# A change to a kernel

A Trainium2 kernel in raw Bass. Each change is traced through the code before it is run; then its result is given, and at the end why.

## The inputs

From the reference program:

~~~python
D_MODEL = 1024
BATCH = 1
SEQ = 256
DEPTH = 2
N_EVEN = (DEPTH + 1) // 2
N_ODD = DEPTH // 2
A_WIDTH = D_MODEL // 2
A_GROUP = 128
A_GROUPS = A_WIDTH // A_GROUP
A_CHUNK = 128
LN_EPS = 1e-5
B_WIDTH = D_MODEL // 2
B_HEAD = 64
B_HEADS = B_WIDTH // B_HEAD
LORA_W = 64
LORA_A = 64
LORA_G = 128
GN_EPS = 64e-5
SHIFT_W = 3 * B_WIDTH + LORA_W + LORA_A + LORA_G
EVEN_IN = 2 * A_WIDTH + SHIFT_W
C_HEAD = 64
C_HEADS = D_MODEL // C_HEAD
C_PATTERNS = ((128, 1), (512, 4), (2048, 16))
Q_BLOCK = 128
NEG_INF = -1e30
D_FF = 2816
CONV_WIDTH = 3
RMS_EPS = 1e-6
N_EVEN_2 = (DEPTH + 1) // 2
N_ODD_2 = DEPTH // 2
N_SUB = 3
FFN_RES = 0.5
D_FF_2 = ((8 * D_MODEL // 3 + 127) // 128) * 128
POOL_WINDOWS = (2, 4, 8, 16)
POOL_GROUPS = len(POOL_WINDOWS)
POOL_DIM = D_MODEL // 2
POOL_GROUP_DIM = POOL_DIM // POOL_GROUPS
D_SSM = D_MODEL
SSD_HEADDIM = 64
SSD_HEADS = D_SSM // SSD_HEADDIM
SSD_GROUPS = 2
D_STATE = 128
CONV_K = 4
CONV_DIM = D_SSM + 2 * SSD_GROUPS * D_STATE
def setup_inputs(seed=0):
    out = dict(first_inputs(seed))
    for name, value in second_inputs(seed + 1).items():
        if name != "x":
            out[name + "_2"] = value
    for name, value in third_inputs(seed + 2).items():
        if name != "x":
            out[name + "_3"] = value
    return out
def setup_inputs(seed=0):
    import zlib
    import numpy as np
    out = dict(_drawn_inputs(seed))
    spreads = {}
    factors = {'ev_ln_g': 5.213,
     'ev_ln_b': 4.75,
     'ev_b_s': 3.521,
     'ev_w2': 6.523,
     'ev_a0': 2.914,
     'ev_k_k': 8.0,
     'ev_k_a': 6.025,
     'ev_gn_g': 6.441,
     'ev_gn_b': 5.47,
     'od_norm': 8.0,
     'pool_scale_2': 5.388,
     'ssd_conv_b_2': 6.823,
     'ssd_d_2': 6.97,
     'ssd_norm_g_2': 3.486,
     'mla_q_norm_g_2': 8.0,
     'mla_kv_norm_g_2': 7.605,
     'gla_out_norm_3': 3.205,
     'conv_b_3': 4.033}
    for name, (base, spread) in spreads.items():
        noise = np.random.default_rng([zlib.crc32(name.encode()), seed]).standard_normal(out[name].shape)
        drawn = base * np.exp(spread * noise) if base else spread * noise
        out[name] = jnp.asarray(drawn.astype(out[name].dtype))
    for name, factor in factors.items():
        out[name] = (out[name] * factor).astype(out[name].dtype)
    return out
~~~

## The kernel

This version passes the check below. Parts that the changes do not touch are left out, as marked.

~~~python
from contextlib import ExitStack
import numpy as np
import concourse.bass as bass
from concourse import mybir
F32 = mybir.dt.float32
F32R = mybir.dt.float32r
I32 = mybir.dt.int32
ALU = mybir.AluOpType
ACT = mybir.ActivationFunctionType
P = 128
T = 256
NCH = T // P
D = 1024
KD = D // P
# ... lines 15 to 19 left out
HALF_E = float(np.exp(-0.5))
STREAM = [
    ("ev_in", "A", 11), ("ev_out", "B", 4), ("ffn0", "F", 33),
    ("qkv", "A", 12), ("od_out", "B", 4), ("ffn1", "F", 33),
    ("ffn2", "F", 33), ("ab_in", "A", 13), ("ab_out", "B", 6), ("ffn3", "F", 33),
# ... lines 25 to 31 stand in the diff
    BASE[_n] = UNITS
    UNITS += _c
VECS = [
    ("ev_norm", 8), ("ev_ln_g", 4), ("ev_ln_b", 4), ("ev_mu", 14), ("ev_a0", 4), ("ev_k_k", 4), ("ev_k_a", 4),
    ("ev_r_k", 4), ("ev_gn_g", 4), ("ev_gn_b", 4), ("ff_norm0", 8), ("ff_norm1", 8), ("od_norm", 8),
    ("final_norm", 8),
    ("norm_g_2", 48), ("mod_b_2", 144), ("pool_scale_2", 4), ("ssd_conv_w_2", 48), ("ssd_conv_b_2", 12),
    ("ssd_d_2", 8), ("ssd_norm_g_2", 8), ("mla_q_norm_g_2", 6), ("mla_kv_norm_g_2", 2), ("final_norm_g_2", 8),
# ... lines 40 to 49 left out
CONSTS = [("tri", 256), ("ident", 128), ("ones", 128), ("blk64", 128), ("eps", 4)]
CCOL = {}
_v = 0
for _n, _c in CONSTS:
# ... lines 54 to 60 stand in the diff
    c[:, 0:128], c[:, 128:256] = s <= t, s < t
    c[:, CCOL["ident"]:CCOL["ident"] + P] = np.eye(P)
    c[:, CCOL["ones"]:CCOL["ones"] + P] = 1
    c[:, CCOL["blk64"]:CCOL["blk64"] + P] = (s // 64) == (t // 64)
    for e, j in EPS_COL.items():
        c[:, CCOL["eps"] + j] = e
# ... lines 67 to 75 left out
    bias = np.where(many > 0, np.log(np.maximum(many, 1)) * 8.0, -1e30)
    out["dil"] = np.concatenate([bias[:P, :P], bias[P:]], 1)
    bias = np.where(d >= 0, 0.0, -1e30)
# ... lines 79 to 88 left out
    out["ssd"] = np.concatenate([np.tile(cnt, (P, 1)), sel.reshape(P, -1)], 1)
# ... lines 90 to 99 left out
class Steps:
# ... lines 101 to 107 left out
    def at(self, name):
        return self.known[name] if self.known is not None else 1
def three_blocks(nc, dram, out, counts):
    S = Steps(counts)
    stack = ExitStack()
    with stack:
        def sb(name, shape, dt=F32):
            return stack.enter_context(nc.sbuf_tensor(name, shape, dt))
        def sem(name):
            return stack.enter_context(nc.semaphore(name))
        ring = sb("ring", [P, SLOTS, UNIT])
        w_hi = sb("w_hi", [P, SLOTS, UNIT], F32R)
        w_lo = sb("w_lo", [P, SLOTS, UNIT], F32R)
        x = sb("x", [P, KD, T])
# ... lines 122 to 127 stand in the diff
        const = sb("const", [P, NCONST])
        mod = sb("mod", [P, 144])
        modg = sb("modg", [P, 48])
        modr = sb("modr", [P, 48])
        mixed_size = 21504
        below = sb("below_mix", [P, 768])
        with ExitStack() as over:
# ... lines 135 to 138 left out
            g_hi = over.enter_context(nc.sbuf_tensor("g_hi", [P, KF, T], F32R))
            g_lo = over.enter_context(nc.sbuf_tensor("g_lo", [P, KF, T], F32R))
        with ExitStack() as over:
            over.enter_context(nc.sbuf_tensor("below", [P, mixed_size - 8 * T], F32))
            e_hi = over.enter_context(nc.sbuf_tensor("e_hi", [P, 4, T], F32R))
            e_lo = over.enter_context(nc.sbuf_tensor("e_lo", [P, 4, T], F32R))
        with ExitStack() as over:
            p_hi = over.enter_context(nc.sbuf_tensor("p_hi", [P, KD, T], F32R))
            over.enter_context(nc.sbuf_tensor("below_a", [P, T], F32))
            a_hi = over.enter_context(nc.sbuf_tensor("a_hi", [P, 4, T], F32R))
            a_lo = over.enter_context(nc.sbuf_tensor("a_lo", [P, 4, T], F32R))
            over.enter_context(nc.sbuf_tensor("below_p", [P, 10752 - 17 * T], F32))
            p_lo = over.enter_context(nc.sbuf_tensor("p_lo", [P, KD, T], F32R))
        with ExitStack() as over:
            over.enter_context(nc.sbuf_tensor("below_o", [P, 9728], F32))
            o_hi = over.enter_context(nc.sbuf_tensor("o_hi", [P, KD, T], F32R))
            o_lo = over.enter_context(nc.sbuf_tensor("o_lo", [P, KD, T], F32R))
        with ExitStack() as over:
            over.enter_context(nc.sbuf_tensor("below_n", [P, 17408], F32))
# ... lines 158 to 162 left out
        ps = [stack.enter_context(nc.psum_tensor(f"ps{i}", [P, 512], F32)) for i in range(8)]
# ... lines 164 to 175 left out
        def after(name):
            return steps[name.split(":")[0]], S.at(name)
        def step(name):
            S.mark(name)
            return steps[name.split(":")[0]], 1
# ... lines 181 to 184 left out
        def V(name, j=0, n=1):
            return vec[:, VCOL[name] + j:VCOL[name] + j + n]
# ... lines 187 to 198 left out
        ones, ident, blk64, tri = C("ones"), C("ident"), C("blk64"), C("tri", 256)
        eps_at = {e: const[:, CCOL["eps"] + j:CCOL["eps"] + j + 1] for e, j in EPS_COL.items()}
# ... lines 201 to 210 left out
        def hi(act, n, i=0):
            if not isinstance(i, int) or n < UNITS:
# ... lines 213 to 215 left out
                act.activation(w_hi[:, n % SLOTS], ring[:, n % SLOTS], ACT.Copy).then_inc(hi_ready, 1)
# ... lines 217 to 233 left out
        def a_unit(pe, n, bank, i=0, blocks=2, ks=KD, parts=None, mid=None):
            pe.wait_ge(lo_ready[n % SLOTS], n // SLOTS + 1 + i)
            s = n % SLOTS
            if parts:
                for k in range(ks):
                    pe.wait_ge(*after(f"act:{parts}.hi{k}"))
                    for b in range(2):
                        c, o = (2 * k + b) * P, ps[bank][:, b * T:(b + 1) * T]
                        pe.matmul(o, w_hi[:, s, c:c + P], h_hi[:, k], start=b == 0 and k == 0, stop=False,
                                  skip_group_check=True)
                        pe.matmul(o, w_lo[:, s, c:c + P], h_hi[:, k], start=False, stop=False, skip_group_check=True)
                for k in range(ks):
                    if k % 2 == 0:
                        pe.wait_ge(*after(f"dve:{parts}.lo{k // 2}"))
                    for b in range(2):
                        c, o = (2 * k + b) * P, ps[bank][:, b * T:(b + 1) * T]
                        done = pe.matmul(o, w_hi[:, s, c:c + P], h_lo[:, k], start=False, stop=b == 1 and k == ks - 1,
                                         skip_group_check=True)
# ... lines 252 to 273 left out
        def b_unit(pe, n, i, a_hi, a_lo, first, last, tag=None, far=False, banks=(2, 3, 4, 5), mid=None):
# ... lines 275 to 280 left out
            for kk, b in tiles:
# ... lines 282 to 284 left out
                done = product(pe, down_block(b, far, banks), (w_hi[:, s, c:c + P], w_lo[:, s, c:c + P]), a_hi(kk), a_lo(kk),
                               first and kk == 0 and (b % 2 == 0 or far and b == 7), last and kk == 1 and b % 2 == 1,
                               skip_group_check=True)
# ... lines 288 to 290 left out
        def norm_act(act, tag, src, kb, size, eps, ready, shift=None, dst=0, split=True, between=None):
# ... lines 292 to 297 left out
        def square_tiles(tag, kb):
            return [(0, 2), (2, 2), (4, 2), (6, 1), (7, 1)] if tag in STAGES else [(k, 2) for k in range(0, kb, 2)]
        def norm_act_squares(act, tag, src, kb, eps, ready, dst=0):
            for q, (k, n) in enumerate(square_tiles(tag, kb)):
                for w in ready(q):
                    act.wait_ge(*w)
                act.activation(hf[:, dst + k:dst + k + n], src[:, k:k + n], ACT.Square).then_inc(*step(f"act:{tag}.sq{q}"))
                if q == 0:
# ... lines 306 to 311 stand in the diff
            for k in range(kb):
                act.wait_ge(*after(f"dve:{tag}.h{k}"))
                src, dest = hf[:, dst + k], h_hi[:, dst + k]
# ... lines 315 to 323 stand in the diff
                                   ALU.add).then_inc(*step(f"pool:{tag}.pair{q}"))
        def keep_warm(pe, n, bank=1):
            for _ in range(n):
                pe.matmul(ps[bank][:, 0:T], ones, tri, start=True, stop=True)
        def norm_pe(pe, tag, kb, dst=0):
            if tag not in STAGES:
                norm_pe_sums(pe, tag, kb, dst)
# ... lines 331 to 336 stand in the diff
                    done = pe.matmul(sums[:, c:c + 1], hf[:, k, c * P:(c + 1) * P], ones[:, 0:1],
                                     start=k == 0 and c == 0, stop=k == 4 and c == 1, skip_group_check=True)
                if k == 0:
                    keep_warm(pe, 1, warm)
            done.then_inc(*step(f"pe:{tag}.ss"))
# ... lines 342 to 347 stand in the diff
                if k % 2 == 0:
                    pe.wait_ge(*after(f"act:{tag}.sq{k // 2}"))
                for c in range(NCH):
                    done = pe.matmul(ps[sums][:, c:c + 1], hf[:, dst + k, c * P:(c + 1) * P], ones[:, 0:1],
                                     start=k == 0 and c == 0, stop=k == kb - 1 and c == 1, skip_group_check=True)
            done.then_inc(*step(f"pe:{tag}.ss"))
        def norm_pe_over(pe, tag):
            over = norm_banks(tag)[1]
            pe.wait_ge(*after(f"dve:{tag}.rstd"))
            for c in range(NCH):
                done = pe.matmul(ps[over][:, c * P:(c + 1) * P], rtok[:, c:c + 1].broadcast_to([P, P]), ident,
                                 start=True, stop=True)
            done.then_inc(*step(f"pe:{tag}.over"))
        def norm_dve(dve, tag, src, kb, gain, shift=None, dst=0, split=True, to=None):
            norm_dve_root(dve, tag)
# ... lines 363 to 369 stand in the diff
            for k in range(kb):
                dve.scalar_tensor_tensor(out=hf[:, dst + k] if to is None else to[:, k], in0=src[:, k],
                                         scalar=gain(k), in1=rstd_over, op0=ALU.mult,
                                         op1=ALU.mult).then_inc(*step(f"dve:{tag}.h{k}"))
            for q in range(kb // 2 if split else 0):
                dve.wait_ge(*after(f"act:{tag}.hi{2 * q + 1}"))
                k = dst + 2 * q
                if shift is None:
                    done = dve.tensor_tensor(h_lo[:, k:k + 2], hf[:, k:k + 2], h_hi[:, k:k + 2], ALU.subtract)
                else:
                    for j in range(2):
                        done = dve.scalar_tensor_tensor(out=h_lo[:, k + j], in0=hf[:, k + j], scalar=shift(k + j),
                                                        in1=h_hi[:, k + j], op0=ALU.add, op1=ALU.subtract)
# ... lines 383 to 388 stand in the diff
                far = tag.startswith("ffn")
                dve.wait_ge(*(after(f"pe:{tag}.b{q}") if q < 3 + far else (unit_done, last_unit + 1)))
                banks = DOWN_BANKS.get(tag, (2, 3, 4, 5))
                for b in range(k, k + n):
                    o = down_block(b, far, banks)
                    if factor is None and n == 1:
                        done = dve.tensor_tensor(x[:, b], o, x[:, b], ALU.add)
# ... lines 396 to 401 left out
                done.then_inc(*step(f"dve:{tag}.res{q}"))
            if between is not None:
                lo_half(dve, between, 1)
        def b_stage_pe(pe, name, waits, tag, shift=0, begin=0):
# ... lines 406 to 450 left out
        def a_stage_act(act, name, off, ch, tok=None, by_token=0, half_last=False, behind={}):
            b = BASE[name]
            def one(n, i):
                act.wait_ge(unit_done, n + 1 + i * 3)
                act.activation(mix[:, bass.ds(off + (n - b) * 512 + i * 1536, 512)], ps[(n - b) % 3][:],
                               ACT.Copy).then_inc(z_free, 1)
                hi(act, n + SLOTS, i)
            groups(act, name, 0, ch - half_last, one)
            if half_last:
                n = b + ch - 1
                act.wait_ge(unit_done, n + 1)
                act.activation(mix[:, off + (ch - 1) * 512:off + (ch - 1) * 512 + T], ps[(n - b) % 3][:, 0:T],
                               ACT.Copy).then_inc(z_free, 1)
                hi(act, n + SLOTS)
            for l in range(ch, ch + by_token):
                act.wait_ge(unit_done, b + l + 1)
                act.activation(tok(l - ch), ps[l % 3][:].rearrange("p (c n) -> p c n", c=2),
                               ACT.Copy).then_inc(z_free, 1)
# ... lines 469 to 478 left out
        FFN_TURNS = 9
# ... lines 480 to 485 left out
        def mod_dve(dve, name, j, turn, i):
# ... lines 487 to 492 left out
            if j == each - 1:
                dve.wait_ge(m_done, u + 1 + i * each)
                c, n = 2 * (u + 1 - each), 2 * each
                dve.tensor_tensor(mod[:, bass.ds(c + i * n, n)], m_sum[:, 0:n],
                                  vec[:, bass.ds(VCOL["mod_b_2"] + c + i * n, n)], ALU.add).then_inc(m_part, 1)
                dve.wait_ge(m_part, MOD_TURN[name][0] + turn + 1 + i)
        MOD_GAINS = {"ffn1": (0, (0,)), "ffn2": (0, (1, 2)), "ffn3": (1, (0,)), "ffn4": (1, (1, 2))}
        def mod_gains(dve, name):
# ... lines 501 to 508 stand in the diff
        def ffn_order(eng, name, up, down):
            b = BASE[name]
            up(0, b, 0), up(1, b + 1, 0)
# ... lines 512 to 536 left out
        def ffn_act(act, name):
            f = int(name[3:])
            conv = name in conv_ffns
            def up(m, n, i):
                e = m % 2
                act.wait_ge(unit_done, n + 1 + i * 3)
                if conv:
# ... lines 544 to 547 left out
                    for half in range(2):
                        done = act.activation(acc[:, e, half], ps[e][:, half * T:(half + 1) * T], ACT.Identity,
                                              scale=vat("fcw" + name[3:], 88 + 22 * half + m + i * 2),
                                              bias=vat("fcb" + name[3:], 22 * half + m + i * 2))
# ... lines 552 to 562 left out
                act.activation(dst, gf[:, e], ACT.Copy).then_inc(ghi_done, 1)
                if m == KF - 1:
                    hi(act, n + SLOTS)
                if m == 1 and name in ("ffn0", "ffn3"):
                    act.wait_ge(load_sem("c"), 16 if name == "ffn0" else 32)
# ... lines 568 to 572 left out
        def ffn_dve(dve, name):
            f = int(name[3:])
            conv = name in conv_ffns
            def up(m, n, i):
                e = m % 2
                if conv:
# ... lines 579 to 581 left out
                    for half in range(2):
                        dve.scalar_tensor_tensor(out=acc[:, e, half, 1:T], in0=zs[:, e, half, 0:T - 1],
                                                 scalar=vat("fcw" + name[3:], 44 + 22 * half + m + i * 2),
                                                 in1=acc[:, e, half, 1:T], op0=ALU.mult,
                                                 op1=ALU.add).then_inc(taps_done, 1)
                    for half in range(2):
                        dve.wait_ge(taps_done, k + half + 1 + i * 8)
                        dve.scalar_tensor_tensor(out=acc[:, e, half, 2:T], in0=zs[:, e, half, 0:T - 2],
                                                 scalar=vat("fcw" + name[3:], 22 * half + m + i * 2),
                                                 in1=acc[:, e, half, 2:T], op0=ALU.mult,
                                                 op1=ALU.add).then_inc(taps_done, 1)
# ... lines 593 to 603 left out
                if name in dve_alone:
                    dve.wait_ge(ghi_done, 22 * f + m + 1 + i * 2)
                    dst, src = (g_lo[:, m], g_hi[:, m]) if isinstance(i, int) else (g_lo[:, m + 2 * i], g_hi[:, m + 2 * i])
                    dve.tensor_tensor(dst, gf[:, e], src, ALU.subtract).then_inc(glo_done, 1)
                if name in MOD_FIRST and m % 2 < MOD_EACH[name]:
                    if not isinstance(i, int):
                        mod_dve(dve, name, m % 2, 1, i)
                    elif m in (2, 3):
                        if m == 2 and name in ("ffn0", "ffn3"):
                            dve.wait_ge(*after(f"act:{name}.c"))
                        mod_dve(dve, name, m % 2, 0, 0)
# ... lines 615 to 620 stand in the diff
        def ffn_pool(pool, name):
            f = int(name[3:])
            def up(m, n, i):
                pool.wait_ge(ghi_done, 22 * f + m + 1 + i * 2)
                dst, src = (g_lo[:, m], g_hi[:, m]) if isinstance(i, int) else (g_lo[:, m + 2 * i], g_hi[:, m + 2 * i])
                pool.tensor_tensor(dst, gf[:, m % 2], src, ALU.subtract).then_inc(glo_done, 1)
# ... lines 627 to 687 left out
        def ev_act_loads(act):
            s = load_sem("ev")
# ... lines 690 to 696 left out
            act.dma_start(gb_rel[32:33], dram["const"][0:1, CCOL["ones"]:CCOL["ones"] + 8]).then_inc(load_sem("rel"), 16)
            act.dma_start(ev_rows[0:1], dram["ev_rows"].rearrange("(a p) n -> a p n", a=1)).then_inc(s, 16)
        def ev_pool(pool):
            pool.wait_ge(load_sem("ev"), 96)
# ... lines 701 to 711 left out
        def ev_pe_early(pe):
            raw, pm = ev_raw, ev_pm
            for l in range(EV_UNITS):
# ... lines 715 to 719 left out
                if l == 5:
                    pe.wait_ge(*after("act:ev.sq"))
# ... lines 722 to 725 left out
                    pe.wait_ge(load_sem("ev"), 96)
# ... lines 727 to 765 left out
        def ev_pe(pe):
# ... lines 767 to 827 left out
            for h in range(0, 8, 2):
                pe.matmul(bank(7, 4, 64)[:, h // 2], ev_m4[1][:, h, 1], ev_v[:, 1, 64 * h:64 * h + 64], start=h == 0, stop=False,
                          skip_group_check=True)
# ... lines 831 to 854 left out
            for h in range(1, 8, 2):
                pe.matmul(bank(6, 4, 64)[:, h // 2], ev_m4[1][:, h, 1], ev_v[:, 1, 64 * h:64 * h + 64], start=h == 1, stop=False,
                          skip_group_check=True)
# ... lines 858 to 877 left out
            for h in range(8):
                r = ev_rows_of(h)
                pe.matmul(bank(7, 4, P)[r, h // 2], ev_z[r, h // 2], ev_ar[r, h // 2, 1, 0], start=h < 2, stop=False,
                          skip_group_check=True)
# ... lines 882 to 908 left out
        def ev_pe_corrections(pe, c, at):
            for h in range(8):
                done = pe.matmul(bank(at, 4, P)[ev_rows_of(h), h // 2], ev_u[:, h], ev_m4[c][:, h, 2], start=False, stop=h > 5,
                                 skip_group_check=True)
# ... lines 913 to 955 left out
        def ev_act_early(act):
            raw, pm = ev_raw, ev_pm
            for l in range(EV_UNITS):
# ... lines 959 to 973 left out
                if l == 5:
                    act.wait_ge(*after("pe:ev.var"))
                    act.activation(rms[:], ps[7][:, 0:T], ACT.Sqrt, scale=1.0 / 512,
                                   bias=eps_at[1e-5]).then_inc(*step("act:ev.std"))
# ... lines 978 to 989 left out
                if l == 8:
# ... lines 991 to 994 left out
                    for b in range(4):
                        done = act.activation(ev_e1[:, b].rearrange("p c e t -> p (c e t)"), ps[3 + b][:], ACT.Exp,
                                              scale=-HALF_E)
# ... lines 998 to 1008 left out
        def ev_act(act):
# ... lines 1010 to 1044 left out
            act.activation(hroot[:, 0], ps[0][:, 0:16], ACT.Sqrt, scale=1.0 / 64,
                           bias=eps_at[64e-5]).then_inc(*step("act:ev.oroot"))
# ... lines 1047 to 1050 left out
        def ev_dve_early(dve):
            raw, pm = ev_raw, ev_pm
            for l in range(EV_UNITS):
# ... lines 1054 to 1058 left out
                if 3 <= l < 10:
                    for b in ORDER[2 * l - 6:2 * l - 4]:
                        dve.wait_ge(*after(f"act:ev.p{b}"))
                        dve.scalar_tensor_tensor(out=pm[:, b, 1:T], in0=raw[:, raw_of[b], 0:T - 1], scalar=V("ev_mu", b),
                                                 in1=pm[:, b, 1:T], op0=ALU.mult, op1=ALU.add).then_inc(*step(f"dve:ev.p{b}"))
                if l == 5:
# ... lines 1065 to 1069 left out
                    dve.reciprocal(rstd[:], rms[:]).then_inc(*step("dve:ev.lrstd"))
                    dve.wait_ge(*after("dve:ev.lrstd"))
                    dve.tensor_tensor(ev_xc, ev_xc, by_block(rstd[:], 4), ALU.mult).then_inc(*step("dve:ev.v1"))
# ... lines 1073 to 1077 left out
                if l == 7:
# ... lines 1079 to 1083 left out
                    dve.tensor_tensor(pm[:, 4:8], pm[:, 4:8], hf[:, 4:8], ALU.mult).then_inc(*step("dve:ev.k"))
                if l == 8:
# ... lines 1086 to 1094 left out
                    dve.reciprocal(hroot[:, 1], hroot[:, 0]).then_inc(*step("dve:ev.krs"))
# ... lines 1096 to 1111 left out
        def ev_dve(dve):
# ... lines 1113 to 1132 left out
            for m in range(16):
# ... lines 1134 to 1139 left out
                dve.tensor_tensor(ev_m4[m // 8][:, m % 8].rearrange("p (f e) t -> p f e t", f=2),
                                  bank(6 + m % 2, 2, 2, P), tri2.unsqueeze(1).broadcast_to([P, 2, 2, P]), ALU.mult).then_inc(*step(f"dve:ev.m4_{m}"))
# ... lines 1142 to 1154 left out
            for l in range(6):
# ... lines 1156 to 1168 left out
                if l == 3:
                    for b in range(4):
                        done = dve.tensor_scalar(ev_bonus[:, b], ev_bonus[:, b], V("ev_gn_b", b), None, ALU.add)
                    done.then_inc(*step("dve:ev.shift"))
# ... lines 1173 to 1190 left out
            dve.reciprocal(hroot[:, 1], hroot[:, 0]).then_inc(*step("dve:ev.ors"))
            dve.wait_ge(*after("pe:ev.oover"))
            for j in range(2):
# ... lines 1194 to 1199 left out
                if j == 0:
                    dve.wait_ge(*after("dve:ev.shift"))
                dve.tensor_tensor(ev_oc[:, s], ev_oc[:, s], ev_bonus[:, s], ALU.add).then_inc(*step(f"dve:ev.ob{j}"))
# ... lines 1203 to 1216 left out
        norm_of = {
            "ev": (lambda k: V("ev_norm", k), None, None),
            "ffn0": (lambda k: V("ff_norm0", k), None, None),
            "dil": (lambda k: V("od_norm", k), None, None),
            "ffn1": (lambda k: V("ff_norm1", k), None, None),
            "ffn2": (gain_of(0, 0), shift_of(0, 0), factor_of(0, 0)),
            "ssd": (gain_of(0, 1), shift_of(0, 1), factor_of(0, 1)),
            "ffn3": (gain_of(0, 2), shift_of(0, 2), factor_of(0, 2)),
# ... lines 1225 to 1234 stand in the diff
        for a, b in (("ev", "ev_out"), ("dil", "od_out"), ("ssd", "ab_out"), ("mla", "mla_o"), ("gla", "mix_out")):
            if b in BASE:
                last_unit[a] = BASE[b] + count[b] - 1
        mixers = {
            "pe": {}, "act": {}, "dve": {}, "pool": {},
        }
        def source_ready(i):
# ... lines 1242 to 1248 stand in the diff
            b_stage_pe(pe, "ev_out", [None, None, "dve:ev.yblo0", "dve:ev.yblo1"], "ev", begin=2)
        def ev_all_act(act):
            ev_act_early(act)
# ... lines 1252 to 1267 left out
        def att_pe_step(pe, a, k):
            t, n = a["tag"], a["heads"] // 2
            if k < n:
# ... lines 1271 to 1274 left out
                last = len(terms[0]) - 1
# ... lines 1276 to 1307 left out
        def att_act_step(act, a, k):
# ... lines 1309 to 1327 left out
            if m >= 0 and m % 2 == 1:
                j = m // 2
                act.wait_ge(*after(f"pe:{t}.o{m}"))
                act.activation(a["to"][0][:, 2 * j:2 * j + 2], bank(6 + j % 2, 2, T), ACT.Copy).then_inc(*step(f"act:{t}.hi{j}"))
# ... lines 1332 to 1334 left out
        def att_dve_step(dve, a, k, between=None):
            t, n = a["tag"], a["heads"] // 2
            if k < n:
# ... lines 1338 to 1340 left out
                for h in (2 * k, 2 * k + 1):
                    for c in range(NCH):
                        done = dve.tensor_tensor_reduce(out=att_rows(a, h, c), in0=scores_of(a, h)[c], in1=a["bias"](h, c),
                                                        scale=1.0, scalar=-3e38, op0=ALU.add, op1=ALU.max,
# ... lines 1345 to 1352 left out
            if 0 <= m < n:
                pair = slice(2 * m, 2 * m + 2)
                dve.wait_ge(*after(f"act:{t}.e{m}"))
                dve.reciprocal(a["st"][:, 3, pair], a["st"][:, 2, pair]).then_inc(*step(f"dve:{t}.r{m}"))
# ... lines 1357 to 1366 left out
                dve.tensor_tensor(a["to"][1][:, 2 * j:2 * j + 2], bank(6 + j % 2, 2, T), a["to"][0][:, 2 * j:2 * j + 2],
                                  ALU.subtract).then_inc(*step(f"dve:{t}.lo{j}"))
# ... lines 1369 to 1378 left out
        dil = {
# ... lines 1380 to 1390 left out
        def dil_pe(pe):
# ... lines 1392 to 1409 left out
            for l in range(4):
                if l < 3:
                    att(12 + l)
                pe.wait_ge(*after(f"dve:dil.att.lo{l}"))
# ... lines 1414 to 1417 left out
        def dil_act(act):
            b = BASE["qkv"]
            act.dma_start(dl_bias, dram["c_dil"]).then_inc(load_sem("dil"), 16)
            for l, (what, j) in enumerate(DIL_ORDER):
# ... lines 1422 to 1426 left out
                else:
                    to = dl_q if what == "q" else dl_k
# ... lines 1429 to 1440 left out
                    dve.wait_ge(load_sem("dil"), 16)
# ... lines 1442 to 1456 left out
        mla = {
            "tag": "mla.att", "heads": 16, "scale": float(1 / np.sqrt(96)),
            "terms": lambda h: [(head_rows(ml_q, h), head_rows(ml_k, h)),
                                (ml_q[32 * (h % 4):32 * (h % 4) + 32, 8 + h // 4],
                                 ml_in[32 * (h % 4):32 * (h % 4) + 32, 8])],
            "v": lambda h, s: ml_v[:, s, 64 * h:64 * h + 64],
# ... lines 1463 to 1471 left out
        def mla_pe(pe):
# ... lines 1473 to 1479 left out
            def turned():
                pe.wait_ge(z_free, z + ML_R + 2)
                pe.wait_ge(load_sem("mla"), 32)
                for j in range(5):
                    src = ml_in[:, 8] if j == 4 else ml_q[:, 8 + j]
                    done = pe.matmul(bank(2 + j // 2, 2, T)[:, j % 2], ml_rot, src, start=True, stop=True)
                done.then_inc(*step("pe:mla.rot"))
            def values():
                n = b + ML_V
                for w in ("act:mla.kv.hi1", "dve:mla.kv.lo0"):
                    pe.wait_ge(*after(w))
                pe.wait_ge(lo_ready[n % SLOTS], n // SLOTS + 1)
                for c in range(NCH):
                    for half in range(2):
                        o = ps[4 + 2 * c + half][:]
                        for kk in range(2):
                            t = slice(c * P, (c + 1) * P)
                            e = kk * D + half * 512
                            wh, wl = w_hi[:, n % SLOTS, e:e + 512], w_lo[:, n % SLOTS, e:e + 512]
                            pe.matmul(o, e_hi[:, kk, t], wh, start=kk == 0, stop=False)
                            pe.matmul(o, e_lo[:, kk, t], wh, start=False, stop=False)
                            done = pe.matmul(o, e_hi[:, kk, t], wl, start=False, stop=kk == 1)
                done.then_inc(unit_done, 1)
# ... lines 1503 to 1533 left out
        def mla_act(act):
# ... lines 1535 to 1537 left out
            def squares(tag, j, dst):
                act.wait_ge(z_free, z + (1 if tag == "mla.kv" else 2 + j))
                src = ml_kv_in if tag == "mla.kv" else ml_q_in[:, 2 * j:2 * j + 2]
# ... lines 1541 to 1545 left out
            for l in range(13):
# ... lines 1547 to 1573 left out
                else:
                    j = 2 * l if l < 4 else 8 + 2 * (l - ML_R) if l < ML_N else 2 * (l - ML_N)
                    to = ml_in if l < 4 else ml_q
# ... lines 1577 to 1603 left out
            dve.wait_ge(load_sem("mla"), 32)
# ... lines 1605 to 1672 left out
            pool.wait_ge(load_sem("ssd"), 32)
# ... lines 1674 to 1762 left out
            pe.wait_ge(load_sem("ssd"), 32)
# ... lines 1764 to 1835 left out
        def ssd_act(act):
            s = load_sem("ssd")
            act.dma_start(sd_const, dram["c_ssd"]).then_inc(s, 16)
            act.dma_start(sd_pw, dram["pool_w"].rearrange("p (g n) -> p g n", g=4)).then_inc(s, 16)
            for l in range(count["ab_in"]):
# ... lines 1841 to 1862 left out
                if 0 <= l - 1 < CONV_UNITS:
                    act.wait_ge(z_free, zbase["ab_in"] + l)
                    for j, k in conv_blocks(l - 1):
                        done = act.activation(sd_cb[:, k], sd_raw[:, j], ACT.Identity, scale=V("ssd_conv_w_2", 36 + k),
                                              bias=V("ssd_conv_b_2", k))
# ... lines 1868 to 1882 left out
            for p in range(8):
# ... lines 1884 to 1886 left out
                for e in range(2):
                    for c in range(NCH):
                        done = act.activation(sd_dm[p % 2][:, e, c], bank((p + 1) % 2, 2, NCH, P)[:, e, c], ACT.Relu, scale=-1.0,
                                              bias=sd_acs[:, c, 2 * p + e:2 * p + e + 1])
# ... lines 1891 to 1907 left out
            act.activation(hroot[:, 0, 0:4], ps[1][:, 0:4], ACT.Sqrt, scale=1.0 / 512,
                           bias=eps_at[1e-6]).then_inc(*step("act:ssd.grms"))
# ... lines 1910 to 2045 left out
        def gla_pe(pe):
            g = BASE["gla_in"]
            def forget():
                pe.wait_ge(load_sem("gla"), 48)
# ... lines 2050 to 2054 left out
            def sums():
# ... lines 2056 to 2101 left out
            def over():
# ... lines 2103 to 2135 left out
        def gla_act(act):
            g = BASE["gla_in"]
            s = load_sem("gla")
# ... lines 2139 to 2143 left out
            act.dma_start(gl_bt, shifted).then_inc(load_sem("bias"), 16)
            def tok(l):
                return gl_va[:, :, T * l:T * l + T] if l < 4 else gl_vb[:, :, T * (l - 4):T * (l - 4) + T]
            def forget():
# ... lines 2148 to 2152 left out
                act.activation(gl_tmp, gl_tmp, ACT.Exp, scale=-1.0).then_inc(*step("act:gla.exp"))
                act.wait_ge(*after("act:gla.exp"))
                act.activation(gl_tmp, gl_tmp, ACT.Ln, bias=1.0).then_inc(*step("act:gla.ln"))
            def decays():
# ... lines 2157 to 2160 left out
                act.activation(gl_f, ps[4][:, 0:4], ACT.Exp, scale=-1 / 16).then_inc(*step("act:gla.e"))
            def inner():
                act.wait_ge(*after("pe:gla.kT"))
                act.activation(gl_kt, bank(5, 4, P), ACT.Copy).then_inc(*step("act:gla.kT"))
# ... lines 2165 to 2173 left out
            def squares():
                act.activation(root[:, 2:3], eps_at[1e-6], ACT.Sqrt)
                for h in range(4):
                    act.wait_ge(*after(f"pe:gla.o{h}"))
                    act.activation(hf[:, 2 * h:2 * h + 2], bank(2 + h, 2, T), ACT.Square).then_inc(*step(f"act:gla.gsq{h}"))
            def rms_():
                act.wait_ge(*after("pe:gla.gss"))
                act.activation(hroot[:, 0, 0:8], ps[6][:, 0:8], ACT.Sqrt, scale=1 / 256,
                               bias=eps_at[1e-6]).then_inc(*step("act:gla.grms"))
            def high():
                for h in range(4):
                    act.wait_ge(*after(f"dve:gla.hn{h}"))
                    act.activation(p_hi[:, 2 * h:2 * h + 2], gl_r[:, 2 * h:2 * h + 2], ACT.Copy).then_inc(*step(f"act:gla.ghi{h}"))
# ... lines 2187 to 2204 left out
            for q in range(4):
                act.wait_ge(*after(f"dve:gla.mx{q}"))
                p = (2 * q + 4) % KD
                act.activation(h_hi[:, p:p + 2], gl_mixed[:, 2 * q:2 * q + 2],
                               ACT.Copy).then_inc(*step(f"act:gla.mhi{q}"))
            hi(act, BASE["br_moba"] + 1 + SLOTS)
            b_stage_act(act, "mix_out", owed=1)
        def gla_dve(dve):
# ... lines 2213 to 2218 left out
            def softplus():
                dve.wait_ge(*after("dve:gla.neg"))
                dve.wait_ge(*after("act:gla.ln"))
                dve.tensor_tensor(gl_sp, gl_sp, gl_tmp, ALU.add).then_inc(*step("dve:gla.sp"))
# ... lines 2223 to 2227 left out
            def masked():
                dve.wait_ge(*after("pe:gla.at"))
# ... lines 2230 to 2242 left out
            def roots():
                dve.wait_ge(*after("act:gla.grms"))
                dve.reciprocal(hroot[:, 1, 0:8], hroot[:, 0, 0:8]).then_inc(*step("dve:gla.grs"))
# ... lines 2246 to 2255 left out
                    s = slice(2 * h, 2 * h + 2)
                    dve.wait_ge(*after(f"act:gla.ghi{h}"))
                    dve.tensor_tensor(p_lo[:, s], gl_r[:, s], p_hi[:, s], ALU.subtract).then_inc(*step(f"dve:gla.glo{h}"))
            before = {6: negative, 7: softplus, 10: decayed, 11: masked, 14: gated, 15: roots, 16: scaled, 18: low}
# ... lines 2260 to 2265 stand in the diff
                    att_dve_step(dve, moba, l - GL_ATT)
                lo(dve, g + l + SLOTS)
            b_stage_dve(dve, "br_gla", owed=1)
# ... lines 2269 to 2278 left out
            for q in range(4):
# ... lines 2280 to 2283 left out
                dve.tensor_tensor(gl_mixed[:, s], gl_mixed[:, s], gl_gb[:, s], ALU.add).then_inc(*step(f"dve:gla.mx{q}"))
# ... lines 2285 to 2292 left out
        with nc.Block() as block:
            @block.sync
            def _(sp):
                sp.dma_start(x[:], dram["x"].rearrange("p (k t) -> p k t", k=KD)).then_inc(x_in, 16)
# ... lines 2297 to 2317 left out
                at = SLOTS
                for s in MOD_FIRST:
                    b, each = BASE[s], MOD_EACH[s]
                    if s in ("ffn0", "ffn3"):
                        units(at, b + 5)
                        at = b + 5
                        sp.wait_ge(*after("dve:ev.res4" if s == "ffn0" else "dve:ssd.res4"))
# ... lines 2325 to 2337 left out
                                sp.wait_ge(m_done, MOD_FIRST[s] + j + 1 + i * each)
                                mod_unit(s, j, 1, i)
                    at = b + 8 + 3 * (FFN_TURNS - 1)
                units(at, UNITS)
# ... lines 2342 to 2348 stand in the diff
                sp.dma_start(out, src[:].rearrange("p k t -> p (k t)")).then_inc(stored, 16)
                sp.wait_ge(stored, 16)
            @block.tensor
            def _(pe):
                pe.wait_ge(const_in, 16)
                for i, s in enumerate(STAGES):
                    norm_pe(pe, s, KD)
# ... lines 2356 to 2360 left out
            def _(act):
                act.wait_ge(const_in, 16)
                owed = None
                for i, s in enumerate(STAGES):
                    norm_act(act, s, x, KD, D, 1e-6, source_ready(i), shift=norm_of[s][1],
                             split=not s.startswith("fin"), between=(lambda: hi(act, 0)) if i == 0 else None)
# ... lines 2367 to 2376 left out
            def _(dve):
                dve.wait_ge(vec_in, 16)
                dve.tensor_scalar(omu[:], V("ev_mu", 0, 14), -1.0, 1.0, ALU.mult, ALU.add)
                dve.tensor_scalar(omka[:], V("ev_k_a", 0, 4), -1.0, 1.0, ALU.mult,
                                  ALU.add).then_inc(*step("dve:ev.omu"))
# ... lines 2382 to 2389 stand in the diff
                    if s.startswith("ffn"):
                        ffn_dve(dve, s)
                    elif s in mixers["dve"]:
                        mixers["dve"][s](dve)
                    if not s.startswith("fin"):
                        residual_dve(dve, s, last_unit[s], norm_of[s][2], between_of(s))
# ... lines 2396 to 2431 left out
def lay_out(a):
    at = {}
# ... lines 2434 to 2538 left out
~~~

## The check

Each version is built for the chip and then run in the instruction-level simulator with its race detector on. The run must end, and the outputs must be finite and agree with the reference within bounds. A version can fail by a data race, a semaphore race, a deadlock, NaN or inf, wrong values, a read of memory that it has not written, or a refusal by the build. The simulator fills memory that was never written with NaN and refuses most reads of bytes that still belong to an earlier tile.

## Change 1, to the kernel above

~~~diff
--- before.py
+++ after.py
@@ -25,7 +25,8 @@
     ("ffn4", "F", 33), ("mla_in", "A", 13), ("mla_o", "B", 4), ("ffn5", "F", 33),
     ("gla_in", "A", 27), ("br_gla", "B", 4), ("br_moba", "B", 2), ("mix_out", "B", 4), ("ffn6", "F", 33),
 ]
-STAGES = ['ev', 'ffn0', 'dil', 'ffn1', 'fin1', 'ffn2', 'ssd', 'ffn3', 'ffn4', 'mla', 'ffn5', 'fin2', 'gla', 'ffn6', 'fin3']
+STAGES = ['ev', 'ffn0', 'dil', 'ffn1', 'ffn2', 'ssd', 'ffn3', 'ffn4', 'mla', 'ffn5', 'gla', 'ffn6', 'fin3']
+TWICE = {"ffn2": "final_norm", "gla": "final_norm_g_2"}
 BASE = {}
 UNITS = 0
 for _n, _k, _c in STREAM:
@@ -54,7 +55,7 @@
     CCOL[_n] = _v
     _v += _c
 NCONST = _v
-EPS_COL = {1e-6: 0, 1e-5: 1, 64e-5: 2}
+EPS_COL = {1e-6: 0, 1e-5: 1, 64e-5: 2, 1e-12: 3}
 def shape_constants():
     s, t = np.arange(P)[:, None], np.arange(P)[None, :]
     c = np.zeros((P, NCONST), np.float32)
@@ -122,6 +123,10 @@
         hf = sb("hf", [P, KD, T])
         root = sb("root", [P, 3])
         rtok = sb("rtok", [P, 2])
+        twice_w = sb("twice_w", [P, 2, KD, 2])
+        twice_g = sb("twice_g", [P, 2, KD])
+        twice_root = sb("twice_root", [P, 4])
+        twice_rtok = sb("twice_rtok", [P, 4])
         rms = sb("rms", [P, T])
         rstd = sb("rstd", [P, T])
         vec = sb("vec", [P, NVEC])
@@ -306,6 +311,13 @@
                     act.activation(root[:, 2:3], eps_at[eps], ACT.Sqrt)
         def norm_act_root(act, tag, size, eps):
             act.wait_ge(*after(f"pe:{tag}.ss"))
+            if tag in TWICE:
+                sums = ps[norm_banks(tag)[0]]
+                act.activation(twice_root[:, 0:2], sums[:, 1:4:2], ACT.Sqrt, scale=1.0 / size,
+                               bias=eps_at[1e-12]).then_inc(*step(f"act:{tag}.rms"))
+                act.activation(twice_root[:, 2:4], sums[:, 0:4:2], ACT.Sqrt, scale=1.0 / size,
+                               bias=eps_at[eps]).then_inc(*step(f"act:{tag}.rms1"))
+                return
             act.activation(root[:, 0:2], ps[norm_banks(tag)[0]][:, 0:2], ACT.Sqrt, scale=1.0 / size,
                            bias=eps_at[eps]).then_inc(*step(f"act:{tag}.rms"))
         def norm_act_parts(act, tag, kb, shift=None, dst=0):
@@ -315,9 +327,14 @@
                 done = act.activation(dest, src, ACT.Copy) if shift is None else \
                     act.activation(dest, src, ACT.Identity, bias=shift(k))
                 done.then_inc(*step(f"act:{tag}.hi{k}"))
+            if tag in TWICE:
+                act.wait_ge(*after(f"pe:{tag}.over1"))
+                act.activation(rstd[:], ps[2][:, 0:T], ACT.Copy).then_inc(*step(f"act:{tag}.over1"))
         def norm_banks(tag):
             return (2, 3) if tag in ("mla.kv", "mla.q") else (4, 7) if tag in ("ffn1", "ffn5") else (0, 7) if tag in STAGES else (6, 7)
         def norm_pool(pool, tag):
+            if tag in TWICE:
+                return
             for q in range(3):
                 pool.wait_ge(*after(f"act:{tag}.sq{q}"))
                 pool.tensor_tensor(hf[:, 2 * q], hf[:, 2 * q], hf[:, 2 * q + 1],
@@ -331,6 +348,9 @@
                 norm_pe_over(pe, tag)
                 return
             sums, warm = ps[norm_banks(tag)[0]], 6 if tag in ("ffn1", "ffn5") else 1
+            if tag in TWICE:
+                norm_pe_twice(pe, tag, sums, warm)
+                return
             for k, w in ((0, "pool:{}.pair0"), (2, "pool:{}.pair1"), (6, "act:{}.sq3"), (7, "act:{}.sq4"), (4, "pool:{}.pair2")):
                 pe.wait_ge(*after(w.format(tag)))
                 for c in range(NCH):
@@ -342,6 +362,26 @@
             keep_warm(pe, 1, warm)
             norm_pe_over(pe, tag)
             keep_warm(pe, 2, warm)
+        def norm_pe_twice(pe, tag, sums, warm):
+            w = list(TWICE).index(tag)
+            for q, (k0, n) in enumerate(square_tiles(tag, KD)):
+                pe.wait_ge(*after(f"act:{tag}.sq{q}"))
+                for k in range(k0, k0 + n):
+                    for c in range(NCH):
+                        done = pe.matmul(sums[:, 2 * c:2 * c + 2], hf[:, k, c * P:(c + 1) * P], twice_w[:, w, k],
+                                         start=k == 0 and c == 0, stop=k == KD - 1 and c == 1, skip_group_check=True)
+                if q == 0:
+                    keep_warm(pe, 1, warm)
+            done.then_inc(*step(f"pe:{tag}.ss"))
+            keep_warm(pe, 1, warm)
+            for j, (made, name, at) in enumerate((("rstd", "over", norm_banks(tag)[1]), ("rstd1", "over1", 2))):
+                pe.wait_ge(*after(f"dve:{tag}.{made}"))
+                for c in range(NCH):
+                    done = pe.matmul(ps[at][:, c * P:(c + 1) * P],
+                                     twice_rtok[:, 2 * j + c:2 * j + c + 1].broadcast_to([P, P]), ident,
+                                     start=True, stop=True)
+                done.then_inc(*step(f"pe:{tag}.{name}"))
+            keep_warm(pe, 1, warm)
         def norm_pe_sums(pe, tag, kb, dst=0):
             sums = norm_banks(tag)[0]
             for k in range(kb):
@@ -363,7 +403,28 @@
             norm_dve_parts(dve, tag, src, kb, gain, shift, dst, split, to)
         def norm_dve_root(dve, tag):
             dve.wait_ge(*after(f"act:{tag}.rms"))
+            if tag in TWICE:
+                dve.reciprocal(twice_rtok[:, 0:2], twice_root[:, 0:2]).then_inc(*step(f"dve:{tag}.rstd"))
+                dve.wait_ge(*after(f"act:{tag}.rms1"))
+                dve.reciprocal(twice_rtok[:, 2:4], twice_root[:, 2:4]).then_inc(*step(f"dve:{tag}.rstd1"))
+                return
             dve.reciprocal(rtok[:], root[:, 0:2]).then_inc(*step(f"dve:{tag}.rstd"))
+        def twice_tables(dve):
+            ones_at = twice_w[:].rearrange("p a k b -> p (a k) b")[:, :, 0]
+            dve.tensor_copy(ones_at, ones[:, 0:2 * KD])
+            for w, name in enumerate(TWICE.values()):
+                g, square = V(name, 0, KD), twice_w[:, w, :, 1]
+                dve.tensor_tensor(square, g, g, ALU.mult).then_inc(*step(f"dve:twice.sq{w}"))
+                dve.wait_ge(*after(f"dve:twice.sq{w}"))
+                dve.tensor_scalar(square, square, 1e-6, None, ALU.add)
+                done = dve.tensor_tensor(twice_g[:, w], g, (V("norm_g_2", 0, KD), V("norm_mix_3", 0, KD))[w], ALU.mult)
+            done.then_inc(*step("dve:twice.tables"))
+        def twice_scaled(dve, tag, k, n):
+            if k == 0:
+                dve.wait_ge(*after(f"act:{tag}.over1"))
+            for b in range(k, k + n):
+                dve.scalar_tensor_tensor(out=x[:, b], in0=x[:, b], scalar=V(TWICE[tag], b), in1=rstd[:], op0=ALU.mult,
+                                         op1=ALU.mult).then_inc(*step(f"dve:{tag}.re{b}"))
         def norm_dve_parts(dve, tag, src, kb, gain, shift=None, dst=0, split=True, to=None):
             dve.wait_ge(*after(f"pe:{tag}.over"))
             rstd_over = ps[norm_banks(tag)[1]][:, 0:T]
@@ -383,6 +444,8 @@
                 done.then_inc(*step(f"dve:{tag}.lo{q}"))
         DOWN_BANKS = {"dil": (2, 3, 0, 1), "mla": (2, 3, 0, 1)}
         def residual_dve(dve, tag, last_unit, factor=None, between=None):
+            if tag in TWICE:
+                dve.wait_ge(*after(f"dve:{tag}.re7"))
             for q, (k, n) in enumerate(square_tiles(tag, KD)):
                 if q == 1 and between is not None:
                     lo_half(dve, between, 0)
@@ -501,8 +564,10 @@
             l, parts = MOD_GAINS[name]
             for q in parts:
                 a, g = 72 * l + 24 * q, 24 * l + 8 * q
+                if g == 0:
+                    dve.wait_ge(*after("dve:twice.tables"))
                 dve.scalar_tensor_tensor(out=modg[:, g:g + 8], in0=mod[:, a + 8:a + 16], scalar=1.0,
-                                         in1=V("norm_g_2", g, 8), op0=ALU.add, op1=ALU.mult)
+                                         in1=V("norm_g_2", g, 8) if g else twice_g[:, 0], op0=ALU.add, op1=ALU.mult)
                 done = dve.tensor_scalar(modr[:, g:g + 8], mod[:, a + 16:a + 24], 1.0 if q == 1 else 0.5, None, ALU.mult)
             done.then_inc(*step(f"dve:mod.{name}"))
             dve.wait_ge(*after(f"dve:mod.{name}"))
@@ -615,6 +680,10 @@
             def down(j, n, i):
                 if name in dve_alone and j < 9:
                     lo(dve, n + SLOTS, i)
+                if j == 0 and name == "ffn0":
+                    twice_tables(dve)
+                if j == 0 and name in TWICE:
+                    twice_scaled(dve, name, 0, KD)
                 if j == 10 and name in MOD_GAINS:
                     mod_gains(dve, name)
             ffn_order(dve, name, up, down)
@@ -1225,10 +1294,8 @@
             "ffn4": (gain_of(1, 0), shift_of(1, 0), factor_of(1, 0)),
             "mla": (gain_of(1, 1), shift_of(1, 1), factor_of(1, 1)),
             "ffn5": (gain_of(1, 2), shift_of(1, 2), factor_of(1, 2)),
-            "gla": (lambda k: V("norm_mix_3", k), None, None),
+            "gla": (lambda k: twice_g[:, 1, k:k + 1], None, None),
             "ffn6": (lambda k: V("norm_ffn_3", k), None, None),
-            "fin1": (lambda k: V("final_norm", k), None, None),
-            "fin2": (lambda k: V("final_norm_g_2", k), None, None),
             "fin3": (lambda k: V("norm_final_3", k), None, None),
         }
         last_unit = dict(ffn_last)
@@ -1242,7 +1309,7 @@
             if i == 0:
                 return lambda q: [(x_in, 16), (vec_in, 16), (const_in, 16)]
             p = STAGES[i - 1]
-            return lambda q: [after(f"dve:{p}.h{(1, 3, 5, 6, 7)[q]}") if p.startswith("fin") else after(f"dve:{p}.res{q}")]
+            return lambda q: [after(f"dve:{p}.res{q}")]
         def ev_all_pe(pe):
             ev_pe_early(pe)
             ev_pe(pe)
@@ -2260,6 +2327,8 @@
             for l in range(27):
                 if l in before:
                     before[l]()
+                if 1 <= l < 5:
+                    twice_scaled(dve, "gla", 2 * l - 2, 2)
                 if l == GL_ATT:
                     dve.wait_ge(load_sem("bias"), 16)
                 if l >= GL_ATT:
@@ -2342,7 +2411,7 @@
                 last = STAGES[-1]
                 if last.startswith("fin"):
                     sp.wait_ge(*after(f"dve:{last}.h7"))
-                    src = hf if last == "fin3" else x
+                    src = hf
                 else:
                     sp.wait_ge(*after(f"dve:{last}.res4"))
                     src = x
@@ -2382,8 +2451,7 @@
                 owed = None
                 lo(dve, 0)
                 for i, s in enumerate(STAGES):
-                    norm_dve(dve, s, x, KD, norm_of[s][0], shift=norm_of[s][1], split=not s.startswith("fin"),
-                             to=x if s.startswith("fin") and s != "fin3" else None)
+                    norm_dve(dve, s, x, KD, norm_of[s][0], shift=norm_of[s][1], split=not s.startswith("fin"))
                     for n in ([1, 2] if i == 0 else [owed] if owed else []):
                         lo(dve, n)
                     owed = None if s.startswith("fin") else last_unit[s] + SLOTS
~~~

### Trace

1. The hunks in order.
 - STAGES loses fin1 and fin2. TWICE names ffn2 and gla.
 - EPS_COL gains 1e-12 at column 3.
 - New SBUF: twice_w [P,2,8,2], twice_g [P,2,8], twice_root [P,4], twice_rtok [P,4].
 - norm_act_root makes two roots. norm_act_parts copies ps[2] to rstd.
 - norm_pool returns early.
 - norm_pe_twice uses banks 0, 1, 7 and 2.
 - norm_dve_root makes two reciprocals. twice_tables and twice_scaled are new.
 - residual_dve waits for re7.
 - mod_gains takes twice_g at g == 0.
 - ffn_dve's down and gla's l = 1..4 call the new helpers.
 - norm_of, source_ready, the final store and the norm_dve call lose the fin1 and fin2 cases.

2. Is the algebra right? The removed stage made y = x·g·r1 with r1 = 1/sqrt(S1/D + 1e-6). The next norm scaled y by 1/sqrt(r1²·S2/D + 1e-6), where S2 = sum of x²g². Dividing r1 through gives x·g/sqrt((S2 + 1e-6·S1)/D + 1e-6·1e-6). The weight g² + 1e-6 and the bias 1e-12 are exactly these. The gains carry g through twice_g: final_norm·norm_g_2 for ffn2, final_norm_g_2·norm_mix_3 for gla. Values agree.

3. Sum layout. For c = 0 the output is columns 0:2, for c = 1 columns 2:4, with ones in even columns and weights in odd ones. `sums[:, 1:4:2]` takes 1 and 3 and `sums[:, 0:4:2]` takes 0 and 2, so twice_root is [r2 c0, r2 c1, r1 c0, r1 c1]. PE uses `2 * j + c`: j = 0 gives 0 and 1 for bank 7; j = 1 gives 2 and 3 for bank 2. Start is set only at k = 0, c = 0. The Trainium skill's PSUM page says that clears the bank's bits and that a later matmul overwrites where a bit is clear, so c = 1 begins correctly. The warm matmul goes to bank 1 and leaves bank 0's bits alone.

4. Do tables exist in time? `if j == 0 and name == "ffn0"` runs twice_tables. The unit arithmetic, `b + 5` then nine turns of three to `b + 32`, makes down 0 a static unit and down 10 the final one. twice_tables fills all 16 ones, squares each gain, waits for sq{w}, then adds 1e-6 in place. PE has no direct wait for the tables, but it waits for act:ffn2.sq, which waits for dve:ffn1.res, later on the DVE queue. The modg product in ffn1 waits for dve:twice.tables. The DMA that fills vec is not printed; DVE waits `vec_in, 16` at its start. DVE reads `ones` in ffn0, long after it depended on ACT results that follow const_in.

5. New operands. The matmul streams an fp32 [P,2] slice; the output is 2 fp32 columns. The strided activation reads of PSUM are fp32. The EPS column 3 fits the four reserved. tensor_copy and tensor_tensor read SBUF at stride 2. All four buffers start at partition 0. The four buffers hold 128 + 64 + 16 + 16 = 224 bytes per partition; the total cannot be formed from the printed lines.

6. Can the norm deadlock? ACT: squares, wait ss, rms, rms1, then wait h0. DVE: wait rms, rstd, wait rms1, rstd1, wait over. PE: ss, warm, wait rstd, over, wait rstd1, over1. DVE produces rstd1 before it waits for over, so PE reaches both products. ACT's last wait, over1, needs only rstd1. No cycle. Removing the pool pairs removes their only printed consumer, the replaced PE loop.

7. hf. Squares stay unsummed in hf[0..7]. DVE overwrites hf[k] after `pe:{tag}.over`, which follows rstd, rms and ss, so PE's reads are complete. The predecessors of ffn2 and gla are ffn1 and ffn5; fin1 and fin2 followed these with the same banks (0,7) and the same res{q} conditions.

8. Bank 2 before: do ffn1's down tiles still sit in it? over1 needs all five squares, so res0 to res4 have finished reading.

9. Bank 2 after: in ffn2, ups use banks 0 and 1 by `ps[e]`. Down tiles need g halves that ACT makes after its over1 copy. In gla, `l % 2` keeps the units in banks 0 and 1, unit 2 in bank 0; bank 2 is first written by `state`, after unit 2 on PE. Unit 0 with parts waits for hi0..hi7 and lo0..lo3, but the copy to rstd comes after hi7. Does anything make `state` wait for the copy? DVE runs `lo(dve, n)` for `owed` = last_unit + SLOTS. Since initially units 0, then 1 and 2 are made, SLOTS appears to be 3, so owed is gla unit b + 2. That half needs ACT's w_hi for it, and PE needs `lo_ready`. On ACT the loop calls norm_act first, copy included; the owed hi falls in the left-out lines behind it. ACT is strict FIFO by the skill, so its increment comes after the copy. The chain closes if the hidden hi stands there, as the `owed = None` before ACT's loop suggests.

10. Bank 0 in both stages: the next unit's write comes after PE waited for rstd1, which follows both root reads. Bank 7 keeps its former reader, DVE's h products.

11. In-place x. DVE's h products read x earlier, and ACT waits for each `dve:{tag}.h{k}` before the over1 copy that `twice_scaled` waits for; ACT's squares read it before ss. In ffn2, twice_scaled covers blocks 0..7 at down 0. In gla, l = 1 gives 0 and 1, l = 2 gives 2 and 3, l = 4 gives 6 and 7; the k == 0 call waits for over1 once. `dve:{tag}.re7` is waited on before any residual add. Thus x becomes y exactly once, and the residual adds to y. The multiplicand rstd holds r1; no other printed write to rstd falls in ffn2 or gla, and ev's reads are far behind.

12. Handoffs. ffn1 to ffn2 and ffn5 to gla now resemble ffn3 to ffn4, where owed crosses directly. The store reads hf for fin3, as before. No printed reference to fin1 or fin2 remains.

13. The algebra, tables, banks and waits hold on the printed lines. The riskiest new access is ACT's read of ps[2] against gla's `state`; `lo(dve, n)` for owed, reached through ACT's later hi, closes it. The forecast is a pass.

Verdict before the run: it passes the check (chance of passing: 77 in 100).

### Result

The version passed the check.

## Why change 1 passed

A near version failed with a data race:

~~~text
PsumBankConflict: PSUM bank conflict (core 0): DVE READ(ps7) and the earlier PE WRITE(ps7) both use PSUM bank 7, partitions 0-31, and nothing orders them: the earlier instruction is PE instruction #5403 and engine DVE is only synchronized with PE instructions through #5401.
Prior Instruction I-4482 :  PE Matmult out=[dt.float32@ps7_set+384:[[512, 128], [1, 128]]] in=[dt.float32@const_set+256:[[644, 128], [1, 128]], dt.float32@twice_rtok_set+3:[[4, 128], [0, 128]]] start_tensor_calc=True stop_tensor_calc=True tile_size=(128, 128) tile_position=(0, 0)  update:S[pe_steps]++1
[cut]
~~~

From that version to this one:

~~~diff
--- before.py
+++ after.py
@@ -328,4 +328,7 @@
                     act.activation(dest, src, ACT.Identity, bias=shift(k))
                 done.then_inc(*step(f"act:{tag}.hi{k}"))
+            if tag in TWICE:
+                act.wait_ge(*after(f"pe:{tag}.over1"))
+                act.activation(rstd[:], ps[2][:, 0:T], ACT.Copy).then_inc(*step(f"act:{tag}.over1"))
         def norm_banks(tag):
             return (2, 3) if tag in ("mla.kv", "mla.q") else (4, 7) if tag in ("ffn1", "ffn5") else (0, 7) if tag in STAGES else (6, 7)
@@ -372,9 +375,8 @@
             done.then_inc(*step(f"pe:{tag}.ss"))
             keep_warm(pe, 1, warm)
-            over = ps[norm_banks(tag)[1]]
-            for j, (made, name) in enumerate((("rstd", "over"), ("rstd1", "over1"))):
+            for j, (made, name, at) in enumerate((("rstd", "over", norm_banks(tag)[1]), ("rstd1", "over1", 2))):
                 pe.wait_ge(*after(f"dve:{tag}.{made}"))
                 for c in range(NCH):
-                    done = pe.matmul(over[:, j * T + c * P:j * T + (c + 1) * P],
+                    done = pe.matmul(ps[at][:, c * P:(c + 1) * P],
                                      twice_rtok[:, 2 * j + c:2 * j + c + 1].broadcast_to([P, P]), ident,
                                      start=True, stop=True)
@@ -420,8 +422,7 @@
         def twice_scaled(dve, tag, k, n):
             if k == 0:
-                dve.wait_ge(*after(f"pe:{tag}.over1"))
-            over1 = ps[norm_banks(tag)[1]][:, T:2 * T]
+                dve.wait_ge(*after(f"act:{tag}.over1"))
             for b in range(k, k + n):
-                dve.scalar_tensor_tensor(out=x[:, b], in0=x[:, b], scalar=V(TWICE[tag], b), in1=over1, op0=ALU.mult,
+                dve.scalar_tensor_tensor(out=x[:, b], in0=x[:, b], scalar=V(TWICE[tag], b), in1=rstd[:], op0=ALU.mult,
                                          op1=ALU.mult).then_inc(*step(f"dve:{tag}.re{b}"))
         def norm_dve_parts(dve, tag, src, kb, gain, shift=None, dst=0, split=True, to=None):
~~~

The easiest place to break was the second broadcast product, `over1`. DVE's h products read `rstd_over = ps[norm_banks(tag)[1]][:, 0:T]`, bank 7, after waiting only for `pe:{tag}.over`. PE goes on to `over1` as soon as `rstd1` is met, and DVE makes `rstd1` before those reads.

The near version put `over1` in the same bank, at `over[:, j * T + c * P:j * T + (c + 1) * P]`. The message's PE write at ps7+384 with `twice_rtok`+3 is j = 1, c = 1 (256 + 128). It says DVE is synchronized only through #5401 while the write is #5403. The DVE read is cut from the message; it is likely an h product.

The deciding rule is in the message and in the Trainium skill's PSUM page: engines must be kept apart by bank and quadrant, so disjoint columns do not help.

Here `norm_banks(tag)[1]), ("rstd1", "over1", 2)` sends `over1` to bank 2. ACT waits for it and copies `ps[2][:, 0:T]` into `rstd`. `twice_scaled` then reads SBUF after `act:{tag}.over1`, so its late reads occupy no PSUM bank.

For gla, `state` reuses bank 2, after unit 2 on PE. `lo(dve, n)` for `owed` likely holds it back until ACT's copy, through lines left out.

On a chip. No chip run of this version is shown, and a pass in the simulator leaves that open.

The trace in hindsight. The forecast was right. One sentence of step 5 is false: `tensor_copy` and the squaring `tensor_tensor` in `twice_tables` read contiguous columns and write `twice_w` at stride 2; only the `tensor_scalar` on `square` reads at stride 2. That slip does not touch the verdict. Steps 8 to 10 decided it: they check bank 2 before and after `over1`, and "Bank 7 keeps its former reader, DVE's h products". The trace does not say why a separate bank is needed: `over1` is free to run during those reads. Step 9 rests on left-out lines: it infers SLOTS as 3 and places the owed `hi` behind `norm_act`. The pass shows the checker found no conflict on bank 2 there, but does not show which line orders it. Step 4's placing of down 0 also leans on the left-out `ffn_order`; the pass is consistent with it.

To carry over. When a change adds a second PSUM result beside one that another engine is still reading, check the ordering by bank and quadrant, not by columns, and see which wait the reader really makes.
